# A change to a kernel

A Trainium2 kernel in raw Bass. Each change is traced through the code before it is run; then its result is given, and at the end why.

## The inputs

From the reference program:

~~~python
D_MODEL = 1024
BATCH = 1
SEQ = 256
DEPTH = 1
NSA_WIDTH = D_MODEL // 2
POOL_WIDTH = D_MODEL // 4
SGU_WIDTH = D_MODEL // 4
MIX_WIDTH = NSA_WIDTH + POOL_WIDTH + SGU_WIDTH
NSA_HEADS = 8
NSA_KV_GROUPS = 2
HEADS_PER_GROUP = NSA_HEADS // NSA_KV_GROUPS
HEAD_DIM = NSA_WIDTH // NSA_HEADS
KV_WIDTH = NSA_KV_GROUPS * HEAD_DIM
GATE_WIDTH = NSA_HEADS * 3
CMP_STRIDE = 16
CMP_LEN = 2 * CMP_STRIDE
CMP_HIDDEN = 2 * HEAD_DIM
SEL_BLOCK = 64
SEL_TOPK = 16
N_LOCAL_SEL = 2
SEL_RATIO = SEL_BLOCK // CMP_STRIDE
SEL_AGG = (1.0, 2.0, 2.0, 2.0, 1.0)
FORCE_SCORE = 1e9
WINDOW = 512
Q_BLOCK = 128
REL_BUCKETS = 32
REL_MAX_DIST = 1024
POOL_WINDOWS = (2, 4, 8, 16)
POOL_GROUPS = len(POOL_WINDOWS)
POOL_CH = POOL_WIDTH // POOL_GROUPS
SGU_GROUPS = 4
SGU_CH = SGU_WIDTH // SGU_GROUPS
SGU_CHUNK = 128
IN_WIDTHS = (NSA_WIDTH, KV_WIDTH, KV_WIDTH, KV_WIDTH, KV_WIDTH, KV_WIDTH, KV_WIDTH,
             GATE_WIDTH, POOL_WIDTH, SGU_WIDTH, SGU_WIDTH)
MEM_LEN = 256
def setup_inputs(seed=0):
    out = dict(first_inputs(seed))
    for name, value in second_inputs(seed + 1).items():
        if name != "x":
            out[name + "_2"] = value
    return out
def setup_inputs(seed=0):
    import zlib
    import numpy as np
    out = dict(_drawn_inputs(seed))
    spreads = {}
    factors = {'cmp_b1': 8.0,
     'cmp_b2': 8.0,
     'sgu_norm_b': 8.0,
     'conv_b': 6.864,
     'mlstm_head_norm_w_2': 7.432}
    for name, (base, spread) in spreads.items():
        noise = np.random.default_rng([zlib.crc32(name.encode()), seed]).standard_normal(out[name].shape)
        drawn = base * np.exp(spread * noise) if base else spread * noise
        out[name] = __import__('jax').numpy.asarray(drawn.astype(out[name].dtype))
    for name, factor in factors.items():
        out[name] = (out[name] * factor).astype(out[name].dtype)
    return out
~~~

## The kernel

This version passes the check below. Parts that the changes do not touch are left out, as marked.

~~~python
from contextlib import ExitStack
import concourse.bass as bass
from concourse import mybir
F32 = mybir.dt.float32
F32R = mybir.dt.float32r
ALU = mybir.AluOpType
ACT = mybir.ActivationFunctionType
AX = mybir.AxisListType
P = 128
S = 256
META = 16
T = META + S
D = 1024
KT = D // P
HEADS, GROUPS, HD = 8, 2, 64
# ... lines 16 to 22 left out
LHEADS = 4
EPS = 1e-6
MASKED = -1.0e30
STRIPS = 4
STRIP = P // STRIPS
EDGE, PITCH, FRAME = 48, 320, 64
# ... lines 29 to 41 left out
TILE = {}
_t = 0
for _name, _n in _LAYOUT:
    TILE[_name] = _t
# ... lines 46 to 64 left out
ACT_LSTM = ACT_CONV + E_TILES
SQ_H1, SQ_FINAL = 32, 40
EARLY = 3
WARM, WARM_SPREAD = 2, 2
# ... lines 69 to 76 stand in the diff
    return slice(k * w, (k + 1) * w) if isinstance(k, int) else bass.ds(k * w, w)
class Chain:
    def __init__(self, eng, sem):
        self.eng, self.sem, self.count = eng, sem, 0
# ... lines 81 to 86 left out
    def note(self, ins):
        ins.then_inc(self.sem, 1)
        self.count += 1
        return ins
    def wait(self):
        self.eng.wait_ge(self.sem, self.count + self.earlier)
    def link(self, ins):
        self.note(ins)
        self.wait()
def build(nc, weights, x_in, mem_in, meta_in, params, final_gain, rel_bias, onehot, out, bias_rows):
    with ExitStack() as ctx:
        def sb(name, shape, dt=F32):
            return ctx.enter_context(nc.sbuf_tensor(name, shape, dt))
        def sem(name):
            return ctx.enter_context(nc.semaphore(name))
        def psum(name, cols):
            return ctx.enter_context(nc.psum_tensor(name, [P, cols], F32))
# ... lines 104 to 116 left out
        ident = sb("ident", [P, P])
# ... lines 118 to 126 left out
        small = sb("small", [P, 160])
# ... lines 128 to 130 left out
        def ar(off, *dims):
            n = 1
            for d in dims:
                n *= d
            v = AR[:, off:off + n]
            if len(dims) == 1:
                return v
            if len(dims) == 2:
                return v.rearrange("p (a b) -> p a b", a=dims[0])
            if len(dims) == 3:
                return v.rearrange("p (a b c) -> p a b c", a=dims[0], b=dims[1])
            return v.rearrange("p (a b c d) -> p a b c d", a=dims[0], b=dims[1], c=dims[2])
        bias = ar(0, HEADS, S)
# ... lines 144 to 178 left out
        squares = [ar(at, 512) for at in (3072, 4608, 5120, 5632)]
# ... lines 180 to 204 left out
        lk = yv.rearrange("p (a b) -> p a b", a=KT)
        lq = sqv[:, 0:2048].rearrange("p (a b) -> p a b", a=KT)
        def heads_of(part):
            flat = part[:, :, :].rearrange("p a b -> p (a b)") if len(part.shape) == 3 else part
# ... lines 209 to 218 stand in the diff
        G = ar(7192, 2, 512)
        PF = ar(8216, L_PARTS)
# ... lines 221 to 227 stand in the diff
        gF = ar(6960, T)
        gA = ar(7232, T)
        gM = ar(7504, T)
        gone = ar(7776, T)
        lf = ar(8048, T)
        negM = ar(8448, T)[0:LHEADS, :]
        negFM = rstd_m[0:LHEADS, :]
        rstd_tok = small[:, 62:64]
        token_root = small[:, 60:62]
        acol = small[:, 0:12].rearrange("p (a b) -> p a b", a=3)
# ... lines 238 to 244 stand in the diff
        SC = psum("scores", 1024)
        PTB = psum("turned", 1024)
        OB = [psum("outs0", 512), psum("outs1", 512)]
        def spread(w):
# ... lines 249 to 288 left out
            sem("scores"), sem("max_ready"), sem("exped"), sem("probs"), sem("turned"), sem("copied"), sem("outs"))
        m_scores, m_max, m_exped, m_probs, m_turned, m_copied, m_outs = (
            sem("m_scores"), sem("m_max"), sem("m_exped"), sem("m_probs"), sem("m_turned"), sem("m_copied"), sem("m_outs"))
        f_init, f_gelu = sem("f_init"), sem("f_gelu")
        c_sig = sem("c_sig")
        g_raw, g_ln, g_rows, g_turned, g_cols = (
            sem("g_raw"), sem("g_ln"), sem("g_rows"), sem("g_turned"), sem("g_cols"))
        g_split, em_ready = sem("g_split"), sem("em_ready")
        l_vturned, l_vhi, l_vcopied = sem("l_vturned"), sem("l_vhi"), sem("l_vcopied")
        l_scores, l_decay, l_masked, l_weighted, l_phi, l_probs, l_num = (
            sem("l_scores"), sem("l_decay"), sem("l_masked"), sem("l_weighted"), sem("l_phi"), sem("l_probs"), sem("l_num"))
        l_den, l_squared, l_mean, l_root, l_scaled = (
            sem("l_den"), sem("l_squared"), sem("l_mean"), sem("l_root"), sem("l_scaled"))
        z_sig, z_freed, l_gated, l_turned = sem("z_sig"), sem("z_freed"), sem("l_gated"), sem("l_turned")
        rows_half, rows_squared, rows_based, rows_root, rows_rstd, rows_left, rows_right, rows_turned = (
# ... lines 304 to 309 left out
        def acc(t):
            return ACC[t % 2]
        def wide_acc(name, r, w):
            return acc(TILE[name] + r)[:, 0:w] if r < 2 else SC[:, (r - 2) * 512:(r - 2) * 512 + w]
        def pool_part(r, j):
            rows = slice(r * HD, (r + 1) * HD)
            return rows, acc(TILE["pool_mix"] + r)[rows, j * S:(j + 1) * S]
        def out_acc(m):
            return (SC[:, 0:S], SC[:, 512:512 + S], OB[0][:, 0:S])[m] if m < EARLY else acc(TILE["w_out"] + m)[:, 0:S]
# ... lines 319 to 324 left out
        def wait_evacuated(eng, t, i=0):
            eng.wait_ge(evacuated[t % 2], t // 2 + 1 + 2 * i)
# ... lines 327 to 333 left out
        def tile_cols(k, w):
            at = EDGE + k * (S if w == S else PITCH)
# ... lines 336 to 358 left out
        block = ctx.enter_context(nc.Block())
# ... lines 360 to 397 left out
        def _(pool):
            chain = Chain(pool, pool_steps)
            def sum_squares(ready, lo):
                ready(0)
                for m in range(1, KT - 1):
                    ready(m)
                    ins = nc.gpsimd.tensor_tensor(SS[:, lo:T], SQ[:, 0, lo:T] if m == 1 else SS[:, lo:T], SQ[:, m, lo:T], ALU.add)
# ... lines 405 to 407 left out
            def rest(pre, lo, h, l):
                for k in range(1, KT, 2):
                    pool.wait_ge(normed_hi, 8 * pre + k + 1)
                    nc.gpsimd.tensor_tensor(l(k), SQ[:, k, lo:T], h(k).bitcast(F32), ALU.subtract).then_inc(rest_pool, 1)
# ... lines 412 to 416 left out
            nc.gpsimd.affine_select(out=pick[:, :], in_=pick[:, :], compare_op=ALU.not_equal, fill=1.0, base=0,
                                    pattern=[[-STRIP, STRIPS]], channel_multiplier=1).then_inc(consts_ready, 1)
            nc.gpsimd.affine_select(out=ident[:, :], in_=ident[:, :], compare_op=ALU.not_equal, fill=1.0, base=0,
                                    pattern=[[-1, P]], channel_multiplier=1).then_inc(consts_ready, 1)
            chain.link(nc.gpsimd.affine_select(out=sel[:, :, :], in_=sel[:, :, :], compare_op=ALU.not_equal, fill=1.0, base=0,
                                               pattern=[[-1, LHEADS], [0, P]], channel_multiplier=1))
            nc.gpsimd.affine_select(out=sel[:, :, :], in_=sel[:, :, :], compare_op=ALU.not_equal, fill=1.0, base=-STRIP,
                                    pattern=[[-1, LHEADS], [0, P]], channel_multiplier=1).then_inc(consts_ready, 1)
# ... lines 425 to 429 left out
            nc.gpsimd.memset(Sc[:, 0, :, CMP_FIRST:NCMP], MASKED).then_inc(sc_masked, 1)
            pool.wait_ge(late_loaded, 16)
            sw = col("sgu_w", 0, 512).rearrange("p (h t) -> p h t", h=4)
            nc.gpsimd.affine_select(out=sw, in_=sw, compare_op=ALU.is_ge, fill=0.0, base=0,
                                    pattern=[[0, 4], [1, P]], channel_multiplier=-1).then_inc(sgu_masked, 1)
# ... lines 435 to 439 left out
            for j, done in enumerate((CHUNK["qa"], CHUNK["cmp"] + 1, CHUNK["cmp"] + 3, CHUNK["qb"])):
                wait_chunk(pool, done)
                pool.dma_start(bias[:, 2 * j:2 * j + 2, :],
# ... lines 443 to 447 left out
            def ffn_pool(p, i, hidden, rest):
# ... lines 449 to 452 left out
                nc.gpsimd.tensor_tensor(rest, Ft[:, p % 2, :], hidden.bitcast(F32), ALU.subtract).then_inc(act_lo, 1)
            with pool.Fori(0, 8) as i:
                for p in (0, 1):
# ... lines 456 to 471 stand in the diff
        def _(act):
            chain = Chain(act, act_steps)
            def hi(n, i=0):
# ... lines 475 to 477 left out
                nc.scalar.activation(w_hi[:, n % SLOTS, :], raw[:, n % SLOTS, :], ACT.Copy).then_inc(hi_ready, 1)
# ... lines 479 to 481 left out
            def load_root():
                nc.scalar.activation(small[:, 157:158], eps_col, ACT.Sqrt)
            def take_token_root(e):
                act.wait_ge(stat_ready, e + 1)
                nc.scalar.activation(token_root, OB[1][:, 0:2], ACT.Sqrt, bias=eps_col).then_inc(root_ready, 1)
            def take_root(e, w, loaded=False, stat=OB[1]):
# ... lines 488 to 490 left out
                nc.scalar.activation(root[:, 0:w // STRIPS], stat[:, 0:w // STRIPS], ACT.Sqrt, bias=eps_col).then_inc(root_ready, 1)
            def keep_rstd(e, w):
                act.wait_ge(rstd_spread, e + 1)
                nc.scalar.activation(rstd[:, T - w:T], spread(w), ACT.Copy).then_inc(rstd_ready, 1)
            def to_hi(pre, lo, dst, k):
                act.wait_ge(normed, k + 1)
                nc.scalar.activation(dst(k), SQ[:, k, lo:T], ACT.Copy).then_inc(normed_hi, 1)
            def to_hi_and_square(lo, u, gain, fill=None):
                for k in range(0, KT, 2):
                    for j in (k, k + 1):
                        act.wait_ge(x_updated, KT * u + j + 1)
                        nc.scalar.activation(XH[:, j, X_EDGE:X_EDGE + T - lo], XR[:, j, lo:T], ACT.Copy, scale=col(gain, j)).then_inc(raw_hi, 1)
# ... lines 503 to 505 left out
            def to_y(t, m, gain, n, src=None):
# ... lines 507 to 513 left out
                else:
                    wait_chunk(act, n)
                    nc.scalar.activation(Y[:, m, META:T], src, ACT.Copy, scale=col(gain, m)).then_inc(y_ready, 1)
# ... lines 517 to 549 left out
            for k in range(KT):
                if k % 4 == 0:
                    act.wait_ge(x_loaded[k // 4], 16)
                nc.scalar.activation(XH[:, k, X_EDGE:X_EDGE + T - META], XR[:, k, META:T], ACT.Copy, scale=col("g_mix_pre", k)).then_inc(normed_hi, 1)
# ... lines 554 to 563 left out
            nc.scalar.activation(rstd_tok, OB[0][:, S:S + 2], ACT.Copy).then_inc(token_rstd, 1)
            def shift(v, name):
                wait_evacuated(act, TILE[name])
                for g in range(GROUPS):
                    nc.scalar.activation(KC2[HD:P, v, g, 0:S - 1], KC2[0:HD, v, g, 1:S], ACT.Copy).then_inc(shifted, 1)
# ... lines 569 to 572 left out
            nc.scalar.activation(AH[:, 2048:3072], RF[:, :, :, :, :].rearrange("p a b c d -> p (a b c d)"), ACT.Copy).then_inc(rf_hi, 1)
# ... lines 574 to 577 left out
            nc.scalar.activation(vec[0:HEADS, :], PTB[0:HEADS, 512:1024], ACT.Copy).then_inc(bias_copied, 1)
            hi(9)
            def swap(j, name):
                wait_evacuated(act, TILE[name])
                for a, b in ((0, HD), (HD, 0)):
                    nc.scalar.activation(kS[a:a + HD, j, :], kT[b:b + HD, j, :], ACT.Copy).then_inc(swapped, 1)
# ... lines 584 to 593 left out
            nc.scalar.activation(rstd_m[:, 0:S], spread_mem(), ACT.Copy).then_inc(mem_rstd, 1)
            act.wait_ge(cmp_hidden, 1)
            nc.scalar.activation(hk, OB[1][:, 0:32], ACT.Gelu_apprx_tanh, bias=col("cmp_b1", 0)).then_inc(cmp_copied, 1)
            act.wait_ge(hc_zero, 1)
            for r in range(4):
                nc.scalar.activation(hc[:, :, r, 0:NCMP], OB[0][:, 0:32].rearrange("p (g c) -> p g c", g=2)[:, :, 0:NCMP],
                                     ACT.Gelu_apprx_tanh, bias=col("cmp_b1", 1)).then_inc(cmp_copied, 1)
# ... lines 601 to 673 left out
            for r in range(2):
                for j in range(2):
                    rows, mixed = pool_part(r, j)
# ... lines 677 to 712 left out
            def m_copy(h):
# ... lines 714 to 716 left out
                nc.scalar.activation(PTm[:, h % 2, :, :], PTB[:, (h % 2) * 512:(h % 2) * 512 + 512].rearrange("p (m t) -> p m t", m=2),
                                     ACT.Copy).then_inc(m_copied, 1)
            def m_hi(h):
                act.wait_ge(m_outs, h + 1)
                nc.scalar.activation(AH[:, EDGE + 2 * h * S:EDGE + (2 * h + 2) * S], OB[h % 2][:, :], ACT.Copy).then_inc(act_hi, 1)
# ... lines 722 to 766 left out
            def ffn_hidden(p, i, dst):
                act.wait_ge(act_ready, p + 1 + 2 * i)
                nc.scalar.activation(dst, Ft[:, p % 2, :], ACT.Copy).then_inc(act_hi, 1)
# ... lines 770 to 789 left out
            def conv_act(i, order=range(4)):
# ... lines 791 to 799 left out
                nc.scalar.activation(a_hi(i, T), Fc, ACT.Copy).then_inc(act_hi, 1)
# ... lines 801 to 804 left out
            for m in range(KT):
# ... lines 806 to 809 left out
                nc.scalar.activation(XH[:, m, X_EDGE:X_EDGE + T], XR[:, m, :], ACT.Copy, scale=col("g_mlstm", m)).then_inc(raw_hi, 1)
# ... lines 811 to 815 left out
            for m in range(KT):
                ahead(CHUNK["lk"] + m)
                to_hi(PRE_H1, 0, l_in(AH, 0), m)
            for m in range(KT):
                ahead(CHUNK["lq"] + m)
                if m == 0:
                    wait_evacuated(act, TILE["lgates"])
                    nc.scalar.activation(gx[0:36, :], gx[0:36, :], ACT.Identity, bias=col("gate_b")[0:36]).then_inc(g_raw, 1)
                    act.wait_ge(g_raw, 1)
                    chain.link(nc.scalar.activation(ge[32:36, :], gx[32:36, :], ACT.Abs))
                    chain.link(nc.scalar.activation(ge[32:36, :], ge[32:36, :], ACT.Exp, scale=-1.0))
                    nc.scalar.activation(gl[32:36, :], ge[32:36, :], ACT.Ln, bias=ones_1[32:36, 0:1]).then_inc(g_ln, 1)
            def decay(h):
                act.wait_ge(l_scores, h + 1)
                if h == 0:
                    act.wait_ge(g_cols, 1)
                    nc.scalar.activation(em, em, ACT.Exp).then_inc(em_ready, 1)
# ... lines 833 to 863 stand in the diff
                    v_hi(m - 2)
                if m == 6:
                    decay(0)
# ... lines 867 to 876 left out
            def l_hi(h):
                for v in range(4):
                    act.wait_ge(l_turned, 2 * h + v // 2 + 1)
                    nc.scalar.activation(l_out(AH, 4 * h + v), SC[:, v * S:(v + 1) * S], ACT.Copy,
                                         scale=col("head_norm", 4 * h + v)).then_inc(act_hi, 1)
            for h in range(LHEADS):
# ... lines 883 to 898 left out
                nc.scalar.activation(lroot, msq, ACT.Sqrt, bias=eps_col, scale=1.0 / 512).then_inc(l_root, 1)
# ... lines 900 to 928 left out
            for b in range(2):
# ... lines 930 to 934 left out
                nc.scalar.activation(final[:, b, 0:512], scaled[:, b, :], ACT.Copy, scale=small[:, 48 + b:49 + b]).then_inc(final_ready[b], 1)
        @block.tensor
        def _(pe):
# ... lines 938 to 1030 left out
            def side_by_side(count, n, t, o, xh, xl, u):
                for c in range(count):
                    begin(n + c, t + c, True, depth=2 if c < 2 else 4)
                for first in range(0, KT, 2):
                    for k in (first, first + 1):
                        cols = slice(k * P, (k + 1) * P)
# ... lines 1037 to 1041 left out
                    for k in (first, first + 1):
                        cols = slice(k * P, (k + 1) * P)
# ... lines 1044 to 1073 left out
            def pair_tokens(n, t, xh, xl, between=None, second=None, bank=None, depth=2, high=False):
# ... lines 1075 to 1082 left out
                for b in range(2):
# ... lines 1084 to 1086 left out
                    for k in range(KT):
                        if between and b == 0 and k == KT // 2:
                            between()
                        cols = slice(k * P, (k + 1) * P)
# ... lines 1091 to 1133 left out
            for c in range(2):
# ... lines 1135 to 1137 left out
                for k in range(KT):
                    j, cols = KT * c + k, slice(k * P, (k + 1) * P)
                    rows = slice(2048 + 64 * j, 2048 + 64 * (j + 1))
# ... lines 1141 to 1198 left out
            def qk(h):
# ... lines 1200 to 1208 left out
                for b in range(2):
                    for c in range(2):
                        rows = slice(c * HD, (c + 1) * HD)
# ... lines 1212 to 1382 left out
            stat_sum(NORM_H1, 2, lambda: pe.wait_ge(sq_ready, SQ_H1 + KT), T)
            for m in range(KT):
                chunk(CHUNK["lk"] + m, TILE["lk"] + m, xha, xla, T, between=(lambda: spread_rstd(NORM_H1, T)) if m == 0 else None)
            for m in range(KT):
                chunk(CHUNK["lq"] + m, TILE["lq"] + m, l_in(AH, META), l_in(AL, META), S, ready=h1_ready if m == 0 else None)
                if m == 6:
# ... lines 1389 to 1397 stand in the diff
            def l_qk(h):
                if h == 0:
                    pe.wait_ge(g_split, 1)
                    wait_evacuated(pe, TILE["lk"] + 7)
                    wait_evacuated(pe, TILE["lq"] + 7)
                elif h >= 2:
# ... lines 1404 to 1416 stand in the diff
                pe.wait_ge(l_probs, 2 * h + 2)
                for q in (1, 0):
                    if h:
                        if q:
                            pe.wait_ge(l_scaled, 4 * h)
# ... lines 1422 to 1428 stand in the diff
                        products += [(hi, VHI[b][:, h, :]), (hi, VLO[b][:, h, :]), (lo, VHI[b][:, h, :])]
                    for i, (p, v) in enumerate(products):
                        for half in range(2):
                            v_part = v[:, 0:258] if half == 0 else v[:, 258:L_COLS]
                            last = nc.tensor.matmul(num_acc(q, half), p, v_part, start=(i == 0), stop=(i == len(products) - 1))
                    last.then_inc(l_num, 1)
            def l_turn(h):
                for v in range(4):
                    for q in range(2):
                        if v == 0:
                            pe.wait_ge(l_gated, 2 * h + q + 1)
                        last = nc.tensor.transpose(SC[:, v * S + q * P:v * S + (q + 1) * P], G[:, q, v * P:(v + 1) * P], ident[:, :])
                    if v % 2:
                        last.then_inc(l_turned, 1)
            def v_turn(m):
                wait_evacuated(pe, TILE["lv"] + m)
                if m >= 2:
                    pe.wait_ge(l_vcopied, m - 1)
                if m == 0:
# ... lines 1448 to 1455 stand in the diff
                    v_turn(m - 1)
                if m == 4:
                    l_qk(0)
# ... lines 1459 to 1467 left out
            for h in range(LHEADS):
                n, t = CHUNK["oz"] + 8 * h, TILE["oz"] + 2 * h
                o = [acc(t)[:, :], acc(t + 1)[:, :]]
                for c in range(4):
# ... lines 1472 to 1480 left out
                    if c == 2 and h + 1 < LHEADS:
# ... lines 1482 to 1512 left out
        def _(dve):
            chain = Chain(dve, vec_steps)
            V = nc.vector
            def lo(n, i=0):
                dve.wait_ge(hi_ready, n + 1 + 4 * i)
                s = n % SLOTS
                V.tensor_tensor(w_lo[:, s, :], raw[:, s, :], w_hi[:, s, :].bitcast(F32), ALU.subtract).then_inc(lo_ready, 1)
# ... lines 1520 to 1527 left out
            def apply_norm(pre, gain, a, r, h, l, k):
# ... lines 1529 to 1532 left out
                if k >= 0 and (pre == PRE_X or k % 2 == 0):
                    dve.wait_ge(normed_hi, 8 * pre + k + 1)
                    V.tensor_tensor(l(k), SQ[:, k, a:T], h(k).bitcast(F32), ALU.subtract).then_inc(normed_lo, 1)
            def raw_rest(u, gain, a, k):
                dve.wait_ge(raw_hi, 8 * u + k + 1)
                V.scalar_tensor_tensor(out=XL[:, k, X_EDGE:X_EDGE + T - a], in0=XR[:, k, a:T], scalar=col(gain, k),
                                       in1=XH[:, k, X_EDGE:X_EDGE + T - a].bitcast(F32), op0=ALU.mult, op1=ALU.subtract).then_inc(raw_lo, 1)
            def post_norm(e, update, gain, a, first=None, between=None):
# ... lines 1541 to 1550 left out
                def add(k, scaled, n=2):
                    dve.wait_ge(vec_steps, scaled)
                    V.tensor_tensor(XR[:, k:k + n, META:T], XR[:, k:k + n, META:T], Y[:, k:k + n, META:T], ALU.add).then_inc(x_updated, n)
# ... lines 1554 to 1571 left out
            def rows_ahead(name, u, per):
                for c in range(2 * per):
                    ahead(CHUNK[name] + c)
                    if c == per + 1:
                        dve.wait_ge(rows_squared, 2 * u + 2)
                        V.tensor_scalar(row_base, row_sq, 1.0 / D, EPS, ALU.mult, ALU.add).then_inc(rows_based, 1)
            def rows_update(name, u, update, post, pre, a):
                t = TILE[name]
                for b in range(2):
# ... lines 1581 to 1586 left out
                    V.tensor_scalar(y_rows[:, b, 512:1024], SC[:, span(b, 512)], rstd_b, None, ALU.mult).then_inc(rows_right, 1)
                def add(k):
# ... lines 1589 to 1612 left out
            for v, name in enumerate(("kc", "vc")):
                n, t = CHUNK[name], TILE[name]
                wait_chunk(dve, n)
                for g in range(GROUPS):
                    rows = slice(g * HD, (g + 1) * HD)
# ... lines 1618 to 1686 left out
            for g in range(GROUPS):
                rows = slice(g * HD, (g + 1) * HD)
# ... lines 1689 to 1845 left out
            for r in range(2):
                dve.wait_ge(mix_hi, 4 + 2 * r)
                for j in range(2):
                    rows, mixed = pool_part(r, j)
# ... lines 1850 to 1922 left out
            def ffn_taps(p, v, i):
# ... lines 1924 to 1927 left out
                V.scalar_tensor_tensor(out=dst[:, 2:S], in0=Ut[:, v, 0:S - 2], scalar=taps[:, span(p + 2 * i, 1), 4 * v],
                                       in1=dst[:, 2:S], op0=ALU.mult, op1=ALU.add).then_inc(u_tapped, 1)
# ... lines 1930 to 1951 left out
            def conv_dve(i, first=False, second=False):
# ... lines 1953 to 1966 left out
                V.scalar_tensor_tensor(out=Yc, in0=CX[:, 0:T], scalar=ctaps[:, span(i, 1), 0], in1=Yc, op0=ALU.mult, op1=ALU.add).then_inc(c_conv, 1)
# ... lines 1968 to 1981 left out
                V.tensor_tensor(a_lo(i, T), Fc, a_hi(i, T).bitcast(F32), ALU.subtract).then_inc(act_lo, 1)
# ... lines 1983 to 1990 left out
            for m in range(KT):
# ... lines 1992 to 1994 left out
                freed(V.tensor_tensor(XR[:, m, :], acc(t)[:, 0:T], XR[:, m, :], ALU.add), t)
# ... lines 1996 to 1999 left out
            def lk_tiles(first, end):
                for m in range(first, end):
                    n, t = CHUNK["lk"] + m, TILE["lk"] + m
                    wait_chunk(dve, n)
                    freed(V.tensor_tensor(lk[:, m, :], acc(t)[:, 0:T], rstd[:, :], ALU.mult), t)
# ... lines 2005 to 2008 left out
            freed(V.tensor_tensor(gx[0:36, :], acc(t)[0:36, 0:T], rstd[0:36, :], ALU.mult), t)
# ... lines 2010 to 2012 left out
            for m in range(KT):
                n, t = CHUNK["lq"] + m, TILE["lq"] + m
                wait_chunk(dve, n)
                freed(V.tensor_scalar(lq[:, m, :], acc(t)[:, 0:S], S ** -0.5, None, ALU.mult), t)
                ahead(n)
# ... lines 2018 to 2028 stand in the diff
                    chain.note(V.tensor_scalar(lf[32:36, :], gx[32:36, :], 0.0, None, ALU.min))
                    chain.wait()
                    dve.wait_ge(g_ln, 1)
                    chain.link(V.tensor_tensor(lf[0:LHEADS, :], lf[32:36, :], gl[32:36, :], ALU.subtract))
                if m == 3:
                    chain.link(V.tensor_tensor_scan(gF[0:LHEADS, :], gone[0:LHEADS, :], lf[0:LHEADS, :], 0.0, ALU.mult, ALU.add))
                    V.tensor_tensor(gA[0:LHEADS, :], gx[0:LHEADS, :], gF[0:LHEADS, :], ALU.subtract).then_inc(g_rows, 1)
                    dve.wait_ge(g_rows, 1)
                    chain.link(V.tensor_tensor_scan(gM[0:LHEADS, :], gone[0:LHEADS, :], gA[0:LHEADS, :], 0.0, ALU.mult, ALU.max))
                if m == 4:
                    V.tensor_scalar(negM, gM[0:LHEADS, :], -1.0, None, ALU.mult).then_inc(g_rows, 1)
                    dve.wait_ge(g_rows, 2)
                    V.tensor_tensor(negFM, negM, gF[0:LHEADS, :], ALU.subtract).then_inc(g_rows, 1)
                    chain.link(V.tensor_copy(rows_hl[0:LHEADS, :], negM[:, META:T]))
                    V.tensor_tensor(rows_hl[STRIP:STRIP + LHEADS, :], negM[:, META:T], rows_hl[0:LHEADS, :].bitcast(F32),
# ... lines 2044 to 2088 stand in the diff
                    l_weights(0)
                if m == 12:
                    probs_lo(0)
            v_lo(E_TILES - 2)
# ... lines 2093 to 2101 left out
            def l_lo(h):
                for v in range(4):
                    e = 4 * h + v
                    dve.wait_ge(act_hi, base_hi + 4 * h + 2 * (v // 2) + 2)
                    V.scalar_tensor_tensor(out=l_out(AL, e), in0=SC[:, v * S:(v + 1) * S], scalar=col("head_norm", e),
                                           in1=l_out(AH, e).bitcast(F32), op0=ALU.mult, op1=ALU.subtract).then_inc(act_lo, 1)
            for h in range(LHEADS):
# ... lines 2109 to 2113 left out
                dve.wait_ge(em_ready, 1)
# ... lines 2115 to 2119 left out
                chain.wait()
# ... lines 2121 to 2124 left out
                chain.wait()
# ... lines 2126 to 2156 left out
                chain.wait()
            gate_z(LHEADS - 1)
            for c in range(16):
# ... lines 2160 to 2162 left out
                if c == 10:
# ... lines 2164 to 2170 left out
                    chain.wait()
                    last.then_inc(half_based, 1)
            for b in range(2):
                dve.wait_ge(final_root, b + 1)
                V.reciprocal(small[:, 48 + b:49 + b], small[:, 46 + b:47 + b]).then_inc(final_rstd, 1)
# ... lines 2176 to 2181 left out
def _pack_weights(np, a):
    ar = np.arange
# ... lines 2184 to 2191 left out
    def deep(w):
        rows = [w[r:r + D] for r in range(0, w.shape[0], D)]
# ... lines 2194 to 2219 left out
    lq, lk, lv, lo, lz, lg = np.split(a["mlstm_in_w_2"][0], [1024, 2048, 4096, 6144, 8192], axis=1)
# ... lines 2221 to 2228 left out
def _pack_params(np, a):
    def cols(v):
        return v.reshape(-1, P).T
    def rows(v):
# ... lines 2233 to 2295 left out
~~~

## The check

Each version is built for the chip and then run in the instruction-level simulator with its race detector on. The run must end, and the outputs must be finite and agree with the reference within bounds. A version can fail by a data race, a semaphore race, a deadlock, NaN or inf, wrong values, a read of memory that it has not written, or a refusal by the build. The simulator fills memory that was never written with NaN and refuses most reads of bytes that still belong to an earlier tile.

## Change 1, to the kernel above

~~~diff
--- before.py
+++ after.py
@@ -69,8 +69,10 @@
 WARM_START = 10
 L_COLS, V_PITCH = 514, 544
 L_PARTS = S + S + P
-L_META, L_FIRST, L_SECOND = slice(0, S), slice(S, 2 * S), slice(2 * S, L_PARTS)
-META_ROWS = 96
+L_TAIL, L_FIRST, L_SECOND = slice(0, 2 * META), slice(S, 2 * S), slice(2 * S, L_PARTS)
+TAIL_ROWS = 3 * STRIP
+TAIL = slice(P - META, P)
+UNMASKED = 1.0e30
 def query(j):
     return (CHUNK["qa"], TILE["qa"]) if j == 0 else (CHUNK["qb"] + j - 1, TILE["qb"] + j - 1)
 def span(k, w):
@@ -209,10 +211,15 @@
             return flat[:, 0:LHEADS * V_PITCH].rearrange("p (h c) -> p h c", h=LHEADS)[:, :, 0:L_COLS]
         VHI, VLO = [heads_of(part) for part in (XH, XL)], [heads_of(part) for part in (AH, AL)]
         mh_flat, ml_flat = MH_all[:, M_EDGE:M_EDGE + KT * S], ML_all[:, M_EDGE:M_EDGE + KT * S]
-        def v_meta(h, rows=slice(0, META_ROWS)):
+        def v_tail(h, rows=slice(0, TAIL_ROWS)):
             return mh_flat[rows, h * L_COLS:(h + 1) * L_COLS] if h < 3 else ml_flat[rows, 0:L_COLS]
         PL = mh_flat[:, 3 * L_COLS:3 * L_COLS + S + P]
         PH = ml_flat[:, L_COLS:L_COLS + L_PARTS]
+        def tails(v):
+            return v.rearrange("p (q c) -> p q c", q=2)[:, :, TAIL]
+        def pair(v):
+            return v.rearrange("p (q c) -> p q c", q=2)
+        PH_tail = tails(PH[0:TAIL_ROWS, 0:S])
         rows_hl = ml_flat[0:STRIP + LHEADS, 1154:1154 + S]
         selr = ml_flat[0:STRIP + LHEADS, 1410:1410 + LHEADS * P].rearrange("p (h c) -> p h c", h=LHEADS)
         so = ar(6168, 2, 512)
@@ -221,7 +228,7 @@
         Dl = ar(9880, L_PARTS)
         late = cst[:, LATE + T:LATE + T + 1024]
         tz = late.rearrange("p (a b) -> p a b", a=2)
-        lvT = late[:, 0:2 * (META_ROWS + S)].rearrange("p (a b) -> p a b", a=2)
+        lvT = late[:, 0:2 * (TAIL_ROWS + S)].rearrange("p (a b) -> p a b", a=2)
         gx = ar(6144, T)
         ge = ar(6416, T)
         gl = ar(6688, T)
@@ -238,7 +245,7 @@
         em = small[:, 64:72]
         den, rden, rden2, ssq, msq, lroot, rroot, lscale = (small[:, a:a + w] for a, w in (
             (72, 2), (74, 2), (76, 2), (78, 4), (82, 2), (84, 2), (86, 2), (88, 2)))
-        absent = small[:, 90:91]
+        tail_mask = ar(8856, 2 * META)
         y_rows = yv[:, 0:2048].rearrange("p (b f) -> p b f", b=2)
         row_sq, row_sq2, row_root, row_base, row_rstd = (small[:, a:a + 2] for a in (100, 102, 104, 106, 108))
         ACC = [psum("acc0", 512), psum("acc1", 512)]
@@ -456,16 +463,24 @@
                     ffn_pool(p, i, a_hi(p + 2 * i), a_lo(p + 2 * i))
             for p in range(16, FFN_TILES):
                 ffn_pool(p, 0, ffn_hi(p), ffn_lo(p))
+            chain.link(nc.gpsimd.memset(tail_mask[0:TAIL_ROWS, :], UNMASKED))
+            for a in range(0, TAIL_ROWS, STRIP):
+                block = tail_mask[a:a + STRIP, :]
+                chain.link(nc.gpsimd.affine_select(out=block, in_=block, compare_op=ALU.is_ge, fill=0.0, base=0,
+                                                   pattern=[[1, 2 * META]], channel_multiplier=-1))
+                second = block[:, META:2 * META]
+                chain.link(nc.gpsimd.affine_select(out=second, in_=second, compare_op=ALU.is_ge, fill=0.0, base=-META,
+                                                   pattern=[[0, META]], channel_multiplier=1))
             with pool.Fori(0, E_TILES) as i:
                 pool.wait_ge(c_conv, i + 1)
                 nc.gpsimd.tensor_tensor(Yc, Yc, rstd[:, :], ALU.mult).then_inc(c_scaled, 1)
             sum_squares(lambda m: pool.wait_ge(sq_ready, SQ_H1 + m + 1), 0)
             rest(PRE_H1, 0, l_in(AH, 0), l_in(AL, 0))
             for h in range(LHEADS):
-                pool.wait_ge(l_decay, 3 * h + 3)
                 for at in (S, 2 * S):
+                    pool.wait_ge(l_decay, 3 * h + 1 + at // S)
                     nc.gpsimd.affine_select(out=Dl[:, at:at + P], in_=Dl[:, at:at + P], compare_op=ALU.is_ge, fill=0.0,
-                                            base=0, pattern=[[1, P]], channel_multiplier=-1).then_inc(l_masked, 1)
+                                            base=META, pattern=[[1, P]], channel_multiplier=-1).then_inc(l_masked, 1)
             pool.wait_ge(l_num, 2 * LHEADS)
             pool.dma_start(final_row, final_gain).then_inc(row_loaded, 16)
         @block.scalar
@@ -833,31 +848,31 @@
                 else:
                     act.wait_ge(l_weighted, 3 * h)
                 rows = SC[:, 640:640 + S]
-                nc.scalar.activation(Dl[0:META_ROWS, L_META], rows[0:META_ROWS, :], ACT.Exp,
-                                     bias=acol[0:META_ROWS, 2, h:h + 1]).then_inc(l_decay, 1)
+                nc.scalar.activation(pair(Dl[0:TAIL_ROWS, L_TAIL]), tails(rows[0:TAIL_ROWS, :]), ACT.Exp,
+                                     bias=acol[0:TAIL_ROWS, 2, h:h + 1]).then_inc(l_decay, 1)
                 nc.scalar.activation(Dl[:, L_FIRST], rows, ACT.Exp, bias=acol[:, 0, h:h + 1]).then_inc(l_decay, 1)
                 nc.scalar.activation(Dl[:, L_SECOND], rows[:, P:S], ACT.Exp, bias=acol[:, 1, h:h + 1]).then_inc(l_decay, 1)
             def probs_hi(h):
                 act.wait_ge(l_weighted, 3 * h + 3)
                 if h:
                     act.wait_ge(l_num, 2 * h)
-                nc.scalar.activation(PH[0:META_ROWS, L_META], PF[0:META_ROWS, L_META], ACT.Copy).then_inc(l_phi, 1)
+                nc.scalar.activation(PH_tail, pair(PF[0:TAIL_ROWS, L_TAIL]), ACT.Copy).then_inc(l_phi, 1)
                 nc.scalar.activation(PH[:, S:L_PARTS], PF[:, S:L_PARTS], ACT.Copy).then_inc(l_phi, 1)
             def v_hi(m):
                 act.wait_ge(l_vturned, m + 1)
                 o, c = OB[m % 2], v_cols(m % 4)
                 for b in range(2):
                     nc.scalar.activation(VHI[b][:, m // 4, c], o[:, b * P:(b + 1) * P], ACT.Copy).then_inc(l_vhi, 1)
-                nc.scalar.activation(v_meta(m // 4)[:, c], o[0:META_ROWS, 2 * P:3 * P], ACT.Copy).then_inc(l_vhi, 1)
+                nc.scalar.activation(v_tail(m // 4)[:, c], o[0:TAIL_ROWS, 2 * P:3 * P], ACT.Copy).then_inc(l_vhi, 1)
             for m in range(E_TILES):
                 n, t = CHUNK["lv"] + m, TILE["lv"] + m
                 ahead(n)
                 wait_chunk(act, n)
                 if m >= 2:
                     act.wait_ge(l_vturned, m - 1)
-                chain.note(nc.scalar.activation(lvT[:, m % 2, 0:META_ROWS].rearrange("p (a b) -> p a b", b=STRIP),
-                                                acc(t)[:, 0:STRIP].unsqueeze(1).to_broadcast([P, META_ROWS // STRIP, STRIP]), ACT.Copy))
-                last = nc.scalar.activation(lvT[:, m % 2, META_ROWS:META_ROWS + S], acc(t)[:, META:T], ACT.Copy)
+                chain.note(nc.scalar.activation(lvT[:, m % 2, 0:TAIL_ROWS].rearrange("p (a q c) -> p a q c", q=2, c=META),
+                                                tails(acc(t)[:, META:T]).unsqueeze(1).to_broadcast([P, TAIL_ROWS // STRIP, 2, META]), ACT.Copy))
+                last = nc.scalar.activation(lvT[:, m % 2, TAIL_ROWS:TAIL_ROWS + S], acc(t)[:, 0:S], ACT.Copy)
                 chain.wait()
                 freed(last, t)
                 if m >= 2:
@@ -1389,9 +1404,9 @@
                     pe.wait_ge(g_rows, 3)
                     unit = ident[0:LHEADS, 0:LHEADS]
                     for b in range(2):
-                        nc.tensor.transpose(OB[0][:, 4 * b:4 * b + 4], gA[0:LHEADS, META + b * P:META + (b + 1) * P], unit)
-                    for a in range(0, META_ROWS, STRIP):
-                        nc.tensor.matmul(OB[0][a:a + STRIP, 8:12], gA[0:LHEADS, 0:STRIP], unit, start=True, stop=True)
+                        nc.tensor.transpose(OB[0][:, 4 * b:4 * b + 4], gA[0:LHEADS, b * P:(b + 1) * P], unit)
+                    for a in range(0, TAIL_ROWS, STRIP):
+                        nc.tensor.matmul(OB[0][a:a + STRIP, 8:12], tails(gA[0:LHEADS, META:T]), unit, start=True, stop=True)
                     for b in range(2):
                         last = nc.tensor.transpose(OB[0][:, 12 + 4 * b:16 + 4 * b], negFM[:, META + b * P:META + (b + 1) * P], unit)
                     last.then_inc(g_turned, 1)
@@ -1404,13 +1419,13 @@
                     pe.wait_ge(act_lo, ACT_LSTM + 4 * (h - 1))
                 nc.tensor.matmul(SC[:, 640:640 + S], selr[:, h, :], rows_hl, start=True, stop=True)
                 for j in range(2):
-                    nc.tensor.matmul(SC[:, 0:S], lk[:, 2 * h + j, META:META + P], lq[:, 2 * h + j, :], start=(j == 0), stop=(j == 1))
+                    nc.tensor.matmul(SC[:, 0:S], lk[:, 2 * h + j, 0:P], lq[:, 2 * h + j, :], start=(j == 0), stop=(j == 1))
                 for j in range(2):
-                    for a in range(0, META_ROWS, STRIP):
-                        nc.tensor.matmul(SC[a:a + STRIP, S:2 * S], lk[:, 2 * h + j, 0:STRIP], lq[:, 2 * h + j, :],
+                    for a in range(0, TAIL_ROWS, STRIP):
+                        nc.tensor.matmul(pair(SC[a:a + STRIP, S:S + 2 * META]), tails(lk[:, 2 * h + j, META:T]), tails(lq[:, 2 * h + j, :]),
                                          start=(j == 0), stop=(j == 1))
                 for j in range(2):
-                    last = nc.tensor.matmul(SC[:, 512:512 + P], lk[:, 2 * h + j, META + P:T], lq[:, 2 * h + j, P:S],
+                    last = nc.tensor.matmul(SC[:, 512:512 + P], lk[:, 2 * h + j, P:S], lq[:, 2 * h + j, P:S],
                                             start=(j == 0), stop=(j == 1))
                 last.then_inc(l_scores, 1)
             def l_pv(h):
@@ -1422,7 +1437,7 @@
                         else:
                             pe.wait_ge(z_freed, 2 * h)
                     cols = slice(q * P, (q + 1) * P)
-                    products = [(PH[0:META_ROWS, L_META][:, cols], v_meta(h))]
+                    products = [(PH[0:TAIL_ROWS, cols], v_tail(h))]
                     for b in range(q + 1):
                         c = cols if b == 0 else slice(S, S + P)
                         hi, lo = PH[:, S:L_PARTS][:, c], PL[:, c]
@@ -1448,8 +1463,8 @@
                     pe.wait_ge(g_cols, 1)
                 o = OB[m % 2]
                 for b in range(2):
-                    nc.tensor.transpose(o[:, b * P:(b + 1) * P], lvT[:, m % 2, META_ROWS + b * P:META_ROWS + (b + 1) * P], ident[:, :])
-                nc.tensor.transpose(o[0:META_ROWS, 2 * P:3 * P], lvT[:, m % 2, 0:META_ROWS], ident[:, :]).then_inc(l_vturned, 1)
+                    nc.tensor.transpose(o[:, b * P:(b + 1) * P], lvT[:, m % 2, TAIL_ROWS + b * P:TAIL_ROWS + (b + 1) * P], ident[:, :])
+                nc.tensor.transpose(o[0:TAIL_ROWS, 2 * P:3 * P], lvT[:, m % 2, 0:TAIL_ROWS], ident[:, :]).then_inc(l_vturned, 1)
             for m in range(E_TILES):
                 chunk(CHUNK["lv"] + m, TILE["lv"] + m, l_in(AH, 0), l_in(AL, 0), T)
                 if m >= 1:
@@ -2018,11 +2033,7 @@
                 if m == 1:
                     dve.wait_ge(consts_ready, 7)
                     chain.note(V.tensor_copy(selr, sel[:, :, :]))
-                    chain.note(V.memset(rows_hl.bitcast(F32), 0.0))
-                    chain.note(V.memset(absent[0:META_ROWS, :], MASKED))
-                    chain.wait()
-                    for a in range(0, META_ROWS, STRIP):
-                        chain.note(V.memset(absent[a:a + META, :], 0.0))
+                    chain.link(V.memset(rows_hl.bitcast(F32), 0.0))
                 if m == 2:
                     chain.note(V.memset(gone[0:LHEADS, :], 1.0))
                     dve.wait_ge(g_raw, 1)
@@ -2044,45 +2055,47 @@
                                     ALU.subtract).then_inc(g_split, 1)
                 if m == 7:
                     dve.wait_ge(g_turned, 1)
-                    chain.note(V.tensor_scalar(acol[0:META_ROWS, 2, :], OB[0][0:META_ROWS, 8:12], absent[0:META_ROWS, :], None, ALU.add))
+                    chain.note(V.tensor_copy(acol[0:TAIL_ROWS, 2, :], OB[0][0:TAIL_ROWS, 8:12]))
                     chain.note(V.tensor_copy(em, OB[0][:, 12:20]))
                     last = V.tensor_copy(acol[:, 0:2, :], OB[0][:, 0:8].rearrange("p (a b) -> p a b", a=2))
                     chain.wait()
                     last.then_inc(g_cols, 1)
             def l_weights(h):
                 dve.wait_ge(l_scores, h + 1)
-                dve.wait_ge(l_decay, 3 * h + 3)
                 if h:
                     dve.wait_ge(l_phi, 2 * h)
-                V.tensor_tensor(PF[0:META_ROWS, L_META], SC[0:META_ROWS, S:2 * S], Dl[0:META_ROWS, L_META], ALU.mult).then_inc(l_weighted, 1)
+                dve.wait_ge(l_decay, 3 * h + 1)
+                chain.link(V.tensor_tensor(Dl[0:TAIL_ROWS, L_TAIL], Dl[0:TAIL_ROWS, L_TAIL], tail_mask[0:TAIL_ROWS, :], ALU.min))
+                V.tensor_tensor(PF[0:TAIL_ROWS, L_TAIL], SC[0:TAIL_ROWS, S:S + 2 * META], Dl[0:TAIL_ROWS, L_TAIL], ALU.mult).then_inc(l_weighted, 1)
                 dve.wait_ge(l_masked, 2 * h + 2)
                 V.tensor_tensor(PF[:, L_FIRST], SC[:, 0:S], Dl[:, L_FIRST], ALU.mult).then_inc(l_weighted, 1)
                 V.tensor_tensor(PF[:, L_SECOND], SC[:, 512:512 + P], Dl[:, L_SECOND], ALU.mult).then_inc(l_weighted, 1)
             def probs_lo(h):
                 dve.wait_ge(l_phi, 2 * h + 2)
-                lows = slice(2 * STRIP, META_ROWS)
+                lows = slice(2 * STRIP, TAIL_ROWS)
                 V.tensor_tensor(PL, PF[:, S:L_PARTS], PH[:, S:L_PARTS].bitcast(F32), ALU.subtract).then_inc(l_probs, 1)
-                V.tensor_tensor(PH[lows, L_META], PF[lows, L_META], PH[lows, L_META].bitcast(F32), ALU.subtract).then_inc(l_probs, 1)
+                V.tensor_tensor(PH_tail[lows], pair(PF[lows, L_TAIL]), PH_tail[lows].bitcast(F32), ALU.subtract).then_inc(l_probs, 1)
             def v_lo(m):
                 dve.wait_ge(l_vhi, 3 * m + 3)
                 o, c = OB[m % 2], v_cols(m % 4)
                 lows = slice(STRIP, 2 * STRIP)
                 for b in range(2):
                     chain.note(V.tensor_tensor(VLO[b][:, m // 4, c], o[:, b * P:(b + 1) * P], VHI[b][:, m // 4, c].bitcast(F32), ALU.subtract))
-                last = V.tensor_tensor(v_meta(m // 4, lows)[:, c], o[lows, 2 * P:3 * P], v_meta(m // 4, lows)[:, c].bitcast(F32), ALU.subtract)
+                last = V.tensor_tensor(v_tail(m // 4, lows)[:, c], o[lows, 2 * P:3 * P], v_tail(m // 4, lows)[:, c].bitcast(F32), ALU.subtract)
                 chain.wait()
                 last.then_inc(l_vcopied, 1)
             for m in range(E_TILES):
                 ahead(CHUNK["lv"] + m)
                 if m == 0:
+                    chain.note(V.memset(PH[0:TAIL_ROWS, 0:S].bitcast(F32), 0.0))
                     for b in range(2):
                         for part, value in ((VHI[b], 1.0), (VLO[b], 0.0)):
                             chain.note(V.memset(part[:, :, S:S + 1].bitcast(F32), value))
                             chain.note(V.memset(part[:, :, S + 1:S + 2].bitcast(F32), 0.0))
                     for h in range(LHEADS):
                         for k, value in enumerate((1.0, 0.0, 1.0)):
-                            chain.note(V.memset(v_meta(h, slice(k * STRIP, (k + 1) * STRIP))[:, S:S + 1].bitcast(F32), value))
-                        chain.note(V.memset(v_meta(h)[:, S + 1:S + 2].bitcast(F32), 0.0))
+                            chain.note(V.memset(v_tail(h, slice(k * STRIP, (k + 1) * STRIP))[:, S:S + 1].bitcast(F32), value))
+                        chain.note(V.memset(v_tail(h)[:, S + 1:S + 2].bitcast(F32), 0.0))
                 if m >= 2:
                     v_lo(m - 2)
                 if m == 8:
~~~

### Trace

1. Hunks in order.
 - Constants: `L_META` (256 columns) becomes `L_TAIL = slice(0, 32)`; `TAIL_ROWS` = 96, `TAIL = slice(112, 128)`, `UNMASKED` = 1e30.
 - Views: `v_tail`, `tails`, `pair`, `PH_tail` of shape [96, 2, 16].
 - `lvT`: same size under the new name.
 - `absent` goes; `tail_mask = ar(8856, 32)` comes.
 - Pool: one memset and six `affine_select`s, linked on `pool_steps`; `l_decay` waits split per mask; base 0 becomes `META`.
 - ACT: `decay`, `probs_hi`, `v_hi` and the `lvT` copies.
 - PE: `gA` turns, `l_qk`, `l_pv`, `v_turn`.
 - DVE: `absent` setup removed, `acol` copied plainly, `l_weights` gains a `min`, `probs_lo` and `v_lo` use tails, one memset of `PH`.

2. Does the new key split cover each causal pair once? Query i sits at position i+16. Block 0 has keys 0..127, block 1 keys 128..255, and the tail has `tails(... META:T)`: positions 128..143 and 256..271. Queries 0..127 reach position 143, so they need block 0 plus keys 128..143. Queries 128..255 need blocks 0 and 1 plus keys 256..271. Only queries 112..127 and 240..255 reach tail keys, exactly `tails(lq[...])`. No key is lost.

3. Are the triangular masks right? Pool keeps `META + q - p >= 0`, that is, p <= q+16. Block 0 with q = 0 keeps keys 0..16, which is right. In block 1 both sides carry 128, so the form is the same. The other half of `L_FIRST` (queries 128..255, keys 0..127) needs no mask.

4. Tail mask, rows p and columns c in 0..31. The first select keeps c >= p. The second, on columns 16..31, keeps p >= 16. Row 3, column 20 (key 131, query 244) becomes 0, as block 1 already counts that key. Row 20, column 4 becomes 0. Row 20, column 25 stays 1e30. Does `channel_multiplier` count from the operand's start at partitions 32 and 64? The select is written per strip on that reading; the Trainium skill does not say. If it counted absolute partitions, strips 1 and 2 would be wrong. This is an open risk.

5. Does `ALU.min` mask correctly? A masked entry becomes min(exp, 0) = 0, and a valid decay stays below 1e30. The product with finite scores is finite, so 0 times inf cannot arise.

6. Who has written `tail_mask` before DVE reads it? Each of the seven Pool instructions is linked, so all have landed before the loop that follows with `.then_inc(c_scaled, 1)`. The later Pool `rest(PRE_H1, ...)` feeds the lq matmuls, and DVE reads those results long before `l_weights(0)`. The order is transitive.

7. Does 8856..8888 belong to something else? `PF` ends at 8216 + 640 = 8856; `Dl` starts at 9880; `negM` ends at 8720; `G` ends at 8216. No printed late view covers it. The AR views at lines 144 to 204 are left out, so an FFN or convolution user cannot be excluded there.

8. Semaphore values for decay. ACT raises `l_decay` three times per head. Pool waits 3h+1+at//S: 3h+2 for at = 256 and 3h+3 for at = 512. For h = 0 these are 2 and 3; for h = 3, 11 and 12. DVE waits 3h+1 before the tail and `l_masked` 2h+2 before the blocks, and Pool's increments imply all three decays. Counts agree.

9. Does the earlier DVE start collide in PSUM? While ACT still reads `SC[:, 640:896]` (bank 1), DVE reads `SC[0:96, 256:288]` (bank 0). The skill's PSUM page makes the collision per bank and quadrant, so these are apart. DVE's read of `SC[:, 512:640]` follows `l_masked`, after ACT's last decay read.

10. The in-place `min` on `Dl[0:96, 0:32]`: DVE does not protect a read after write, but `chain.link` waits before the multiply. ACT's next decay waits `l_weighted >= 3*h`, after the previous head's multiply. Closed.

11. `PH` zeros. `PH[0:96, 0:256]` is multiplied whole in `l_pv`, but only 32 columns are written per head. DVE clears it at m = 0, noted on the chain; the `min` link waits for every noted step, and ACT's `probs_hi(0)` waits `l_weighted` 3. So the clear precedes the writes, and later heads rewrite the same 32 columns. `PH` occupies 514..1154 of `ml_flat`, beside `v_tail(3)` (0..514) and `rows_hl` (from 1154). Disjoint.

12. Hi/lo rows. ACT writes rounded probabilities to rows 0..95; DVE replaces 64..95 with the rest. Values hold hi in rows 0..95, and DVE replaces 32..63 with lo. Products are hi·hi, hi·lo, lo·hi. The ones column of `v_tail` uses 1, 0, 1, which matches for the denominator.

13. Value turn. `lvT[:, m%2, 0:96]` is split (3, 2, 16), and the source [P,1,2,16] is broadcast to [P,3,2,16]; counts agree. Columns 96..351 get `acc(t)[:, 0:S]`, keys 0..255. `v_turn` takes them in 128s and the tail into `o[0:96, 256:384]`. Good.

14. PE operands. Tail score: stationary [128, 2, 16] gives 32 columns, moving [128, 2, 16] gives 32, output [32, 2, 16] lies inside bank 0. Every group of SC's bank 0 closes before the next begins: block 0 runs j = 0, 1 first, then the strips, with one quadrant each. `first_mm` clears bits only, so block 0's finished sums remain. Is a stationary operand with two free dims accepted? The skill's SBUF page describes operands as a start with a list of steps and counts, and dim 0 is still the partition. No refusal follows from that; the builder's own shape test is not shown.

15. `acol`: the strip matmul puts A of tail keys into rows 0..31, 32..63 and 64..95 of `OB[0][.., 8:12]`, in the order of the tail scores. Block columns take keys `b*P`. `negFM` stays on query positions. The removed `absent` is no longer needed, since all 32 rows are real keys.

16. Removed waits in hunk m == 1: `chain.link` after the `rows_hl` memset also waits for the noted `selr` copy. Nothing else relied on the dropped memsets. The local name `block` in Pool's function leaves the outer `@block.scalar` intact.

17. Weighing: the arithmetic, counts and orders close on printed lines. What remains is step 7's unseen users of 8856, step 4's partition base and step 14's builder test. The riskiest new access is DVE's read of `tail_mask` in the `min`; Pool's `chain.link` calls before `.then_inc(c_scaled, 1)` close its order. The forecast is a pass, with a race on the mask's bytes as the main alternative.

Verdict before the run: it passes the check (chance of passing: 73 in 100).

### Result

The version was refused by the build.

~~~text
AssertionError: matmul: the stationary operand (lhsT) lowers to [[10600, 4], [128, 2], [1, 16]], which must be a [K, M] pattern with exactly one free dimension (got 3 dims including the partition dim); slice or rearrange lhsT so its free dims merge (the compiler back end: "RHS AP can only have one free dimension")
  line 2306, in kernel: build(nc, *args, out, bias_rows)
  line 951, in build: @block.tensor
  line 1409, in _: nc.tensor.matmul(OB[0][a:a + STRIP, 8:12], tails(gA[0:LHEADS, META:T]), unit, start=True, stop=True)
~~~

## Trying a fix

The message says that a stationary operand may have one free dimension. At line 1409 `tails(gA[0:LHEADS, META:T])` lowers to partition `[10600, 4]` and two free dimensions, `[128, 2]` and `[1, 16]`: positions 128..143 and 256..271. These runs lie 128 apart, so they cannot merge. Change 1 set this off by replacing the contiguous `gA[0:LHEADS, 0:STRIP]`. Step 14 raised the question for the scores but expected no refusal. `tails(lk[:, 2 * h + j, META:T])` has the same slip.

A repair must supply the same rows from contiguous stationary slices, with output starting on a strip. For `gA`, the window 240..271 fills 32 rows, then 128..143 overwrites the first 16. For scores, `tail_mask` keeps only the two diagonal 16-by-16 blocks, so each query half can take its own 32-key window. No copy or buffer is needed.

~~~diff
--- before.py
+++ after.py
@@ -1407,5 +1407,6 @@
                         nc.tensor.transpose(OB[0][:, 4 * b:4 * b + 4], gA[0:LHEADS, b * P:(b + 1) * P], unit)
                     for a in range(0, TAIL_ROWS, STRIP):
-                        nc.tensor.matmul(OB[0][a:a + STRIP, 8:12], tails(gA[0:LHEADS, META:T]), unit, start=True, stop=True)
+                        nc.tensor.matmul(OB[0][a:a + STRIP, 8:12], gA[0:LHEADS, T - STRIP:T], unit, start=True, stop=True)
+                        nc.tensor.matmul(OB[0][a:a + META, 8:12], gA[0:LHEADS, P:P + META], unit, start=True, stop=True)
                     for b in range(2):
                         last = nc.tensor.transpose(OB[0][:, 12 + 4 * b:16 + 4 * b], negFM[:, META + b * P:META + (b + 1) * P], unit)
@@ -1421,8 +1422,9 @@
                 for j in range(2):
                     nc.tensor.matmul(SC[:, 0:S], lk[:, 2 * h + j, 0:P], lq[:, 2 * h + j, :], start=(j == 0), stop=(j == 1))
-                for j in range(2):
-                    for a in range(0, TAIL_ROWS, STRIP):
-                        nc.tensor.matmul(pair(SC[a:a + STRIP, S:S + 2 * META]), tails(lk[:, 2 * h + j, META:T]), tails(lq[:, 2 * h + j, :]),
-                                         start=(j == 0), stop=(j == 1))
+                for q, key in enumerate((P, T - STRIP)):
+                    for j in range(2):
+                        for a in range(0, TAIL_ROWS, STRIP):
+                            nc.tensor.matmul(SC[a:a + STRIP, S + q * META:S + (q + 1) * META], lk[:, 2 * h + j, key:key + STRIP],
+                                             lq[:, 2 * h + j, (q + 1) * P - META:(q + 1) * P], start=(j == 0), stop=(j == 1))
                 for j in range(2):
                     last = nc.tensor.matmul(SC[:, 512:512 + P], lk[:, 2 * h + j, P:S], lq[:, 2 * h + j, P:S],
~~~

Both stationary operands become single runs, and no semaphore count changes. In each quadrant the first query half closes its group before the second starts, so clearing the written-bits costs no partial sum. The unwanted score rows are finite and the mask zeroes them. The overlapping `gA` write relies on TensorE program order. The larger risks are older ones that the refusal hid: unseen users of `tail_mask` at 8856, and another shape test. A pass is somewhat more likely than not. Chance of passing: 66 in 100.

The patched version passed the check.

The run confirms that the patch cures the fault for the check; nothing ran on a chip. No order is added and the change stays whole, at the price of three more `gA` matmuls and six more score matmuls per head. No run tested the score hunk alone. "must supply the same rows from contiguous stationary slices" is too strict: one stepped free dimension meets the message's rule, and the score windows also carry other keys, which `tail_mask` zeroes.

## Why change 1 failed

The deciding rule is the builder's, stated in its message: `lhsT` takes one free dimension, so two blocks of 16 columns count as two unless one step and count covers both. Before the change, `gA[0:LHEADS, 0:STRIP]` and `lk[:, 2 * h + j, 0:STRIP]` were single runs and met it. The build stopped at the `gA` call, so a refusal of the `lk` call is likely but not run.

On a chip. The build refuses this version, so no program exists and nothing reaches a chip.

The trace in hindsight. Step 14 went wrong. It asked whether a stationary operand with two free dims is accepted and answered "No refusal follows from that". Its support was the general form of an operand, a start with step and count pairs; that tells what the encoding can hold, not what the builder admits as `lhsT`. Step 14 itself left "the builder's own shape test is not shown", and step 17 listed it, so it should have weighed more in the forecast.

Step 15 passed the line that the build refused: it followed where the strip matmul's results land and never worked out the shape of the stationary operand.

Step 17's main alternative, a race on the mask's bytes, has no support in the result: the patched version keeps `tail_mask` at 8856 with the same writes and passes. Step 4's mask lines are also unchanged there.

Step 14 also says that every group of SC's bank 0 closes before the next begins. That is false for the strips: `for j in range(2)` runs outside `for a in range(0, TAIL_ROWS, STRIP)`, so the three strip groups are open together. It does no harm, because each strip has its own quadrant. The patched version keeps the strips innermost and puts the query halves outside `j`, so that within a quadrant one half's group closes before the other begins.

To carry over. When a change turns the stationary slice of a plain matmul (no `perf_mode`) into a strided view, write out its step and count pairs and check that the free dims merge into one, because there this builder refuses a second free dim on `lhsT`. Gathered columns can then come, for example, from a packed copy, with a wait for it, or from one matmul per run, with any unwanted rows overwritten or masked.
